# A change to a kernel

A Trainium2 kernel in raw Bass. Each change is traced through the code before it is run; then its result is given, and at the end why.

## The inputs

From the reference program:

~~~python
D_MODEL = 2048
BATCH = 1
SEQ = 256
DEPTH = 2
N_MIXERS = 2
GRID_W = 64
NORM_EPS = 1e-6
MLSTM_HEADS = 4
MLSTM_V_DIM = D_MODEL // MLSTM_HEADS
MLSTM_QK_DIM = MLSTM_V_DIM // 2
MLSTM_CHUNK = 128
MLSTM_F_BIAS_LO = 3.0
MLSTM_F_BIAS_HI = 6.0
MLSTM_IN = 2 * MLSTM_HEADS * MLSTM_QK_DIM + 2 * MLSTM_HEADS * MLSTM_V_DIM + 4 * MLSTM_HEADS
ATTN_HEAD_DIM = 128
ATTN_Q_HEADS = D_MODEL // ATTN_HEAD_DIM
ATTN_KV_HEADS = 4
ATTN_GROUPS = ATTN_Q_HEADS // ATTN_KV_HEADS
ATTN_Q_BLOCK = 128
ROPE_THETA = 10000.0
ATTN_IN = (ATTN_Q_HEADS + 2 * ATTN_KV_HEADS) * ATTN_HEAD_DIM
PEER_HEADS = 8
PEER_N_KEYS = 128
PEER_EXPERTS = PEER_N_KEYS ** 2
PEER_TOPK = 16
PEER_QUERY_DIM = 256
PEER_HALF = PEER_QUERY_DIM // 2
PEER_TOKEN_BLOCK = 128
PEER_V_SCALE = PEER_HEADS ** -0.5
kernel_name = "hybrid_mlstm_axialgqa_peer_encoder"
_drawn_inputs = setup_inputs
def setup_inputs(seed: int = 0) -> dict:
    key = jax.random.key(seed)
    ks = jax.random.split(key, 17)
    n_a = (DEPTH + N_MIXERS - 1) // N_MIXERS
    n_b = DEPTH // N_MIXERS
    f32 = jnp.float32
    nrm = lambda k, shape, scale: jax.random.normal(k, shape, f32) * scale
    gain = lambda k, shape: 1.0 + 0.05 * jax.random.normal(k, shape, f32)
    nq = ATTN_Q_HEADS * ATTN_HEAD_DIM
    f_bias = jnp.linspace(MLSTM_F_BIAS_LO, MLSTM_F_BIAS_HI, MLSTM_HEADS, dtype=f32)
    base = jnp.array([0.0, 1.0, 0.0, 1.0], f32)[:, None] * f_bias[None, :]
    return {
        'x': nrm(ks[0], (BATCH, SEQ, D_MODEL), 1.0),
        'ln_mix': gain(ks[1], (DEPTH, D_MODEL)),
        'ln_ffn': gain(ks[2], (DEPTH, D_MODEL)),
        'mlstm_w_in': nrm(ks[3], (n_a, D_MODEL, MLSTM_IN), D_MODEL ** -0.5),
        'mlstm_gate_bias': base[None] + nrm(ks[4], (n_a, 4, MLSTM_HEADS), 0.1),
        'mlstm_head_norm': gain(ks[5], (n_a, MLSTM_HEADS, MLSTM_V_DIM)),
        'mlstm_w_out': nrm(ks[6], (n_a, MLSTM_HEADS * MLSTM_V_DIM, D_MODEL), (MLSTM_HEADS * MLSTM_V_DIM) ** -0.5),
        'attn_w_in': nrm(ks[7], (n_b, D_MODEL, ATTN_IN), D_MODEL ** -0.5),
        'attn_q_norm': gain(ks[8], (n_b, ATTN_HEAD_DIM)),
        'attn_k_norm': gain(ks[9], (n_b, ATTN_HEAD_DIM)),
        'attn_w_out': nrm(ks[10], (n_b, nq, D_MODEL), nq ** -0.5),
        'peer_wq': nrm(ks[11], (DEPTH, D_MODEL, PEER_HEADS * PEER_QUERY_DIM), D_MODEL ** -0.5),
        'peer_k1': nrm(ks[12], (DEPTH, PEER_N_KEYS, PEER_HALF), PEER_HALF ** -0.5),
        'peer_k2': nrm(ks[13], (DEPTH, PEER_N_KEYS, PEER_HALF), PEER_HALF ** -0.5),
        'peer_u': nrm(ks[14], (DEPTH, PEER_EXPERTS, D_MODEL), D_MODEL ** -0.5),
        'peer_v': nrm(ks[15], (DEPTH, PEER_EXPERTS, D_MODEL), PEER_V_SCALE),
    }
def setup_inputs(seed=0):
    import zlib
    import numpy as np
    out = dict(_drawn_inputs(seed))
    spreads = {}
    factors = {'attn_q_norm': 4.857, 'attn_k_norm': 4.643}
    for name, (base, spread) in spreads.items():
        noise = np.random.default_rng([zlib.crc32(name.encode()), seed]).standard_normal(out[name].shape)
        drawn = base * np.exp(spread * noise) if base else spread * noise
        out[name] = __import__('jax').numpy.asarray(drawn.astype(out[name].dtype))
    for name, factor in factors.items():
        out[name] = (out[name] * factor).astype(out[name].dtype)
    return out
~~~

## The kernel

This version passes the check below. Parts that the changes do not touch are left out, as marked.

~~~python
import concourse.bass as bass
from concourse import mybir
from contextlib import ExitStack
import numpy as np
F32 = mybir.dt.float32
F32R = mybir.dt.float32r
U32 = mybir.dt.uint32
ALU = mybir.AluOpType
ACT = mybir.ActivationFunctionType
AX = mybir.AxisListType
P = 128
GRID_W = 64
# ... lines 13 to 17 left out
C_ID, C_IOTA, C_POW = 0, 128, 256
# ... lines 19 to 55 left out
class Steps:
    def __init__(self, eng, sem):
        self.eng, self.sem, self.n, self.loop = eng, sem, 0, 0
    def did(self, ins):
        self.n += 1
        ins.then_inc(self.sem, 1)
        return self.loop + self.n
    def need(self, count):
        self.eng.wait_ge(self.sem, count)
def trunk_kernel(nc, consts, x, ln_mix, ln_ffn, m_w_in, m_gate_bias, m_head_norm, m_w_out,
                 a_w_in, a_q_norm, a_k_norm, a_w_out, wq, k1T, k2T, u0_tab, u1_tab, vd0_tab, vd1_tab, vg0_tab, vg1_tab, out):
    D = x.shape[-1]
    KT = D // P
    NB = x.shape[1] // P
# ... lines 70 to 76 left out
    HEADS = wq.shape[1]
    TOPK = 16
    CH = 512
    QK = KT // 4
    SLOT = QK * CH
    RING = 12
    NU = 12
    ND, NG = 3, 6
    DENSE = 1024
    UNITS = NB * HEADS
    assert SLOT == D and NB == 2 and T == 256 and M_V == CH and DH == P
    with ExitStack() as ctx:
# ... lines 89 to 94 left out
        def parts_in(name, cols, host, at=0):
            return nc.alloc_sbuf_tensor_at(name, [P, cols], F32R, offset=placed[host] + 4 * at)
        def sem(name):
            return ctx.enter_context(nc.semaphore(name))
# ... lines 99 to 105 left out
        gain = sb("gain", D)
        bias = sb("bias", 16)
# ... lines 108 to 115 left out
        numbers = const[:, C_IOTA:C_IOTA + P]
        gelu_c = const[:, C_GELU:C_GELU + 1]
        xb = [x_sb[:, b * D:(b + 1) * D] for b in range(NB)]
        ring = [ring_sb[:, s * SLOT:(s + 1) * SLOT] for s in range(RING)]
# ... lines 120 to 124 left out
        attn_lo = parts_in("attn_lo", KT * T, "arena", 3 * NB * D)[:, :].rearrange("p (k t) -> p k t", t=T)
        w_gate_parts = parts_in("w_gate_parts", 2 * KT * 16, "ring_sb", 11 * SLOT)
        w_gate_hi, w_gate_lo = (w_gate_parts[:, i * KT * 16:(i + 1) * KT * 16] for i in range(2))
        gatesT = ring[10][0:16, 0:T]
        xn = [arena[:, b * D:(b + 1) * D] for b in range(NB)]
        yT = arena[:, 2 * D:4 * D].rearrange("p (k t) -> p k t", t=T)
        ssq, ms, rstd = small[:, 0:2], small[:, 8:10], small[:, 16:18]
        ssq4 = small[:, 24:32]
        u_tab, vd_tab, vg_tab = [u0_tab, u1_tab], [vd0_tab, vd1_tab], [vg0_tab, vg1_tab]
        banks = [ctx.enter_context(nc.psum_tensor(f"bank{i}", [P, CH], F32)) for i in range(8)]
        acc, trb, mis = banks[0:4], banks[4:6], banks[6:8]
# ... lines 136 to 139 left out
        ssq_ready, ms_ready, rstd_ready, xn_ready = sem("ssq_ready"), sem("ms_ready"), sem("rstd_ready"), sem("xn_ready")
# ... lines 141 to 164 left out
        rq_full, rq_out, sc_full, sc_out = (sem(n) for n in ("rq_full", "rq_out", "sc_full", "sc_out"))
        top_ready, gexp_ready, idx_ready = (sem(n) for n in ("top_ready", "gexp_ready", "idx_ready"))
        idx_first_ready = sem("idx_first_ready")
        u_landed = [sem(f"u_landed{s}") for s in range(NU)]
# ... lines 169 to 174 stand in the diff
        keys_landed = [sem(f"keys_landed{j}") for j in range(4)]
        bank_done = sem("bank_done")
        gates_ready = sem("gates_ready")
        x_out, stored = sem("x_out"), sem("stored")
        mproj = arena[:, 0:3 * NB * D].rearrange("p (b n) -> p b n", b=NB)
# ... lines 180 to 185 left out
        m_PT = ring[11].rearrange("p (h s t) -> p h s t", h=M_HEADS, s=NB)
# ... lines 187 to 193 left out
        h_junk = ring[10][:, 0:CH]
        h_bank = [acc[0], acc[1], mis[0], mis[1]]
# ... lines 196 to 207 left out
        a_kT = ring[10][:, 0:A_KV * T].rearrange("p (k t) -> p k t", t=T)
        a_P = [ring[11][:, i * 512:(i + 1) * 512].rearrange("p (b s) -> p b s", b=NB) for i in range(2)]
        a_PT = [ring[11][:, 1024 + i * 512:1024 + (i + 1) * 512].rearrange("p (s t) -> p s t", s=NB) for i in range(2)]
# ... lines 211 to 217 left out
        wq_odd = [arena[:, (4 + i) * D:(5 + i) * D].rearrange("p (k n) -> p k n", n=2 * P) for i in range(2)]
        wq_even = [wq_more[:, i * D:(i + 1) * D].rearrange("p (k n) -> p k n", n=2 * P) for i in range(2)]
# ... lines 220 to 235 left out
        w_all = [gate_rows[:, b * P:(b + 1) * P] for b in range(NB)]
        dots = [tile(16), tile(16)]
        e_x2, e_t, e_th, e_p = (tile(16) for i in range(4))
        picks_T = q_T[:, 0:3 * P]
        LAYER_TILES = UNITS * TOPK
        PICKS = HEADS * TOPK
        assert PICKS == P
        rows_1 = actT_sb[:, 0:D]
# ... lines 244 to 257 stand in the diff
        wq0_slot = [ring[2 * FIRST_QUERY_SLOT + i].rearrange("p (k n) -> p k n", n=2 * P) for i in range(2)]
        GR = {}
        n_groups = 0
# ... lines 261 to 273 left out
        def wait_groups(eng, first, n):
            for par in range(2):
                last = max((g for g in range(first, first + n) if g % 2 == par), default=None)
                if last is not None:
                    eng.wait_ge(tr_out[par], last // 2 + 1)
        def copy_group(eng, copy, g, dst, cols=512, rows=P):
            eng.wait_ge(tr_full[g % 2], g // 2 + 1)
            src = trb[g % 2][0:rows, 0:cols]
# ... lines 282 to 290 left out
        def copy_y(eng, copy, l, c, b):
            copy_group(eng, copy, y_group(l, c, b), yT[:, 4 * c:4 * c + 4, b * P:(b + 1) * P])
# ... lines 293 to 331 left out
        def queries_at(u):
            at = {7 + 2 * i: (u + 2, i) for i in range(4)} if u + 2 < HEADS else {}
# ... lines 334 to 337 left out
        def scored_head(u):
            return u + 1 if u < HEADS - 1 else None
# ... lines 340 to 345 left out
        def settle(eng):
            eng.sem_inc(waits_passed["pool" if eng is pool_engine[0] else "dve"], 1)
# ... lines 348 to 350 left out
        def _(sp):
            sp.dma_start(xb[0][:, 0:CH], x[0, 0:P, 0:CH]).then_inc(x0_first_in, 16)
            def load_quarter(w, columns, dst, j, landed=w_landed):
                sp.dma_start(dst.rearrange("p (k n) -> p k n", n=CH),
                             w[j * CH:(j + 1) * CH, columns].rearrange("(k p) n -> p k n", p=P)).then_inc(landed[j], 16)
            def load_chunks(w, first, n, column=0, skip=0):
                with sp.Fori(skip, n) as c:
                    for j in range(4):
                        sp.wait_ge(w_used, c * 4 + (4 * first + j + 1))
                        load_quarter(w, bass.ds(c * CH + column * CH, CH), ring[2 * j], j)
            def load_queries(l):
                keys = [k1T, k2T]
                for i in range(2):
                    if l:
                        sp.wait_ge(sc_out, HEADS + 1)
                    sp.dma_start(keysT[:, i * P:(i + 1) * P], keys[i][l]).then_inc(keys_in, 16)
                rows = wq.rearrange("l h p n -> (l h p) n")
                def load(h, slots, landed):
                    for i in range(2):
                        sp.dma_start(slots[i].rearrange("p k n -> p (k n)"),
                                     rows[bass.ds(h * P + l * HEADS * P, P), i * SLOT:(i + 1) * SLOT]).then_inc(landed[i], 16)
                load(0, wq0_slot, wq0_landed)
                for h in range(1, HEADS):
                    if h > 2:
                        sp.wait_ge(rq_full, h + l * (HEADS + 1))
                    if h % 2:
                        load(h, wq_odd, wq_odd_landed)
                    else:
                        load(h, wq_even, wq_even_landed)
# ... lines 380 to 386 stand in the diff
                                 vd_tab[l][2 * p:2 * p + 2].rearrange("i p n -> p i n")).then_inc(vd_landed[p % ND], 16)
                    if l == 0 and p in KEYS_BEHIND:
                        j = KEYS_BEHIND.index(p)
                        sp.wait_ge(vd_used, 24 + 8 * j)
                        load_quarter(a_w_in[0], slice(4 * CH, 5 * CH), w_raw(16, j), j, keys_landed)
                        sp.sem_inc(w_landed[j], 16)
            KEYS_BEHIND = [28 + 8 * j for j in range(4)]
            load_quarter(m_w_in[0], slice(0, CH), ring[0], 0)
            sp.dma_start(xb[0][:, CH:D], x[0, 0:P, CH:D]).then_inc(x_in[0], 16)
            sp.dma_start(gain[:, CH:D], ln_mix[0, CH:D].partition_broadcast(P)).then_inc(gain_in, 16)
            load_quarter(m_w_in[0], slice(0, CH), ring[2], 1)
            sp.dma_start(xb[1], x[0, P:2 * P, :]).then_inc(x_in[1], 16)
            for j in range(2, 4):
                load_quarter(m_w_in[0], slice(0, CH), ring[2 * j], j)
            load_chunks(m_w_in[0], *W_CH["m_in"], skip=1)
            load_chunks(m_w_out[0], *W_CH["m_out"])
            sp.wait_ge(h_ready, 8)
            load_queries(0)
            for i, g in enumerate((a_q_norm, a_k_norm)):
                sp.dma_start(qkgain[:, i * P:(i + 1) * P], g[0].partition_broadcast(P)).then_inc(qkg_in, 16)
            load_dense(0)
            sp.wait_ge(vd_used, D_PAIRS - 1)
            load_quarter(a_w_in[0], slice(5 * CH, 6 * CH), w_raw(17, 0), 0)
            sp.wait_ge(vg_added, NB * PICKS)
            load_quarter(a_w_in[0], slice(5 * CH, 6 * CH), w_raw(17, 1), 1)
            for j in range(2, 4):
                sp.wait_ge(w_used, 4 * 17 + j + 1)
                load_quarter(a_w_in[0], slice(5 * CH, 6 * CH), w_raw(17, j), j)
            load_chunks(a_w_in[0], W_CH["a_in"][0] + 2, 4)
            load_chunks(a_w_out[0], *W_CH["a_out"])
            sp.wait_ge(o_full, A_HEADS)
            load_queries(1)
            load_dense(1)
            for b in range(NB):
                sp.wait_ge(vg_added, 2 * NB * PICKS - 1 + b)
                sp.dma_start(out[0, b * P:(b + 1) * P, DENSE:D], xb[b][:, DENSE:D]).then_inc(stored, 16)
            for b in range(NB):
                for n in range(2):
                    sp.wait_ge(x_out, 2 * NB + 2 * b + n + 1)
                    sp.dma_start(out[0, b * P:(b + 1) * P, n * CH:(n + 1) * CH],
                                 xb[b][:, n * CH:(n + 1) * CH]).then_inc(stored, 16)
            sp.wait_ge(stored, 16 * 6)
        @block.gpsimd
        def _(pool):
            pool_engine[0] = pool
            minus_half = const[:, C_POW:C_POW + 8]
            def first_rows():
                for b in range(NB):
                    for q in range(4):
# ... lines 436 to 438 left out
                        elif (b, q) == (0, 1):
                            pool.wait_ge(x_in[0], 16)
                            pool.wait_ge(gain_in, 16)
                        elif q == 0:
                            pool.wait_ge(x_in[1], 16)
                        cols = slice(q * CH, (q + 1) * CH)
                        nc.gpsimd.tensor_tensor(xn[b][:, cols], xb[b][:, cols], gain[:, cols],
                                                ALU.mult).then_inc(first_y_ready if q < 3 else xn_ready, 1)
            def rsqrt_of(out_, in_, n):
                return nc.gpsimd.tensor_tensor(out_, in_, minus_half[:, 0:n], ALU.pow)
            def norm(s, blocks=range(NB)):
# ... lines 450 to 455 stand in the diff
                    gu = l * UNITS + u
                    if u == 0:
                        pool.wait_ge(idx_first_ready, l + 1)
                    for k in range(TOPK):
                        i = u * TOPK + k
                        if k == (8 if u == 0 else 0):
                            pool.wait_ge(idx_ready, gu + 1)
                        col = (u % HEADS) * TOPK + k
                        rows_at = idx_first[:, k:k + 1] if i < 8 else idx_all[u // HEADS][:, col:col + 1]
                        if i < 8 and i % 2 == 0:
                            pool.wait_ge(w_used, quarters - 3 + i // 2)
                        if i == FIRST_QUERY_SLOT:
                            norm(2 * l + 1, [1])
# ... lines 469 to 487 stand in the diff
                    out=g_slot[j % NG], out_offset=None, in_=vg_tab[l],
                    in_offset=bass.IndirectOffsetOnAxis(ap=idx_all[b][:, p:p + 1], axis=0),
# ... lines 490 to 495 stand in the diff
            pool.wait_ge(consts_in, 16)
            norm(0)
            for b in range(NB):
# ... lines 499 to 509 left out
        def _(act):
            st = Steps(act, act_done)
# ... lines 512 to 514 left out
            def load_gain(i):
                act.dma_start(gain[:, :], gains[i].partition_broadcast(P)).then_inc(gain_in, 16)
            def square(s, b):
# ... lines 518 to 521 left out
                else:
                    act.wait_ge(vg_added, (s // 2) * NB * PICKS)
                    act.wait_ge(x_out, 2 * (NB * (s // 2 - 1) + b + 1))
                junk = arena[:, (4 + b) * D:(5 + b) * D] if s == 0 else xn[b]
                nc.scalar.activation(junk, xb[b], ACT.Square, accum_out=ssq[:, b:b + 1]).then_inc(ssq_ready, 1)
            def square_part(l, c, b):
# ... lines 528 to 531 left out
                nc.scalar.activation(sq_junk, xb[b][:, c * CH:(c + 1) * CH], ACT.Square,
                                     accum_out=ssq4[:, 4 * b + c:4 * b + c + 1]).then_inc(ssq4_ready, 1)
# ... lines 534 to 559 left out
            act.dma_start(gain[:, 0:CH], gains[0][0:CH].partition_broadcast(P)).then_inc(gain_first_in, 16)
# ... lines 561 to 567 left out
            act.dma_start(bias[:, :], m_gate_bias[0].rearrange("t h -> (t h)").partition_broadcast(P)).then_inc(wg_in, 16)
# ... lines 569 to 577 left out
            act.wait_ge(xn_ready, 2)
# ... lines 579 to 609 left out
            for i in range(16):
                nc.scalar.activation(m_D(i), m_D(i), ACT.Exp,
                                     bias=m_negM[:, i:i + 1]).then_inc(decay_ready, 1)
# ... lines 613 to 618 left out
            for i in range(8):
# ... lines 620 to 622 left out
                if i:
                    st.need(st.n)
                st.did(nc.scalar.activation(h_junk, h_bank[i % 4][:, :], ACT.Square, accum_out=h_ssq[:, i:i + 1]))
# ... lines 626 to 640 left out
            def peer(l):
                def router_query(h, blocks=slice(0, NB)):
                    n = h + (l * (HEADS + 1) + 1) if blocks != slice(0, 1) else l * (HEADS + 1)
                    lo, hi = blocks.start, blocks.stop
                    act.wait_ge(rq_full, n + 1)
                    q_t = [t.rearrange("p (s t) -> p s t", s=2)[:, :, lo * P:hi * P] for t in (q_T[:, :], mis[0][:, :])]
                    nc.scalar.copy(*q_t).then_inc(rq_out, 1)
                def router_scores(h, blocks=slice(0, NB)):
                    n = h + (l * (HEADS + 1) + 1) if blocks != slice(0, 1) else l * (HEADS + 1)
# ... lines 650 to 652 left out
                    for b in range(lo, hi):
                        dst = scur[:, :] if (h, hi) == (0, 1) else scores_bh[:, b, h * (2 * P):(h + 1) * (2 * P)]
                        last = nc.scalar.activation(dst, mis[1][:, b * 2 * P:(b + 1) * 2 * P], ACT.Copy,
                                                    scale=rstd[:, b:b + 1])
                    last.then_inc(sc_out, 1)
                def gate_exp(gu):
                    act.wait_ge(top_ready, gu + 1)
                    nc.scalar.activation(g_exp[:, :], c_top[:, :], ACT.Exp, bias=negmax[:, :],
                                         accum_out=g_sum[:, :]).then_inc(gexp_ready, 1)
                def picks_copied(b):
                    if b:
# ... lines 664 to 681 stand in the diff
                    dst = experts_W[b].rearrange("p (i t) -> p t i", t=P)[:, GROUP * g:GROUP * (g + 1), :]
                    copy(dst, mis[g % 2][:, :].rearrange("p (t i) -> p t i", i=P)).then_inc(wb_out, 1)
                def unit(u):
                    gu = l * UNITS + u
                    head, (query_copy_at, _, scores_copy_at) = scored_head(u), scored_at(u)
                    for k in range(TOPK):
                        i = u * TOPK + k
                        if k == choice_at(u)[1] + 1 and u < UNITS - 1:
                            gate_exp(gu + 1)
                        if k == 0:
                            act.wait_ge(gates_ready, gu + 1)
                        if i == HEADS * TOPK + 1:
# ... lines 694 to 700 stand in the diff
                        n = st.did(nc.scalar.activation(e_t[:, c], e_x2[:, c], ACT.Identity, bias=gelu_c,
                                                        scale=GELU_C * GELU_A))
                        st.need(n)
                        n = st.did(nc.scalar.activation(e_th[:, c], d[:, c], ACT.Tanh, scale=e_t[:, c]))
                        st.need(n)
                        nc.scalar.activation(w_all[u // HEADS][:, at:at + 1], e_th[:, c], ACT.Identity,
                                             bias=e_p[:, c], scale=e_p[:, c]).then_inc(weight_done, 1)
# ... lines 708 to 713 left out
                        g, odd = divmod(i - HEADS * TOPK - 2, 2)
                        if 0 <= g < GROUPS and not odd:
                            onehot_group(0, g)
                        g, odd = divmod(i - HEADS * TOPK - 5, 2)
                        if 0 <= g < GROUPS and not odd:
# ... lines 719 to 725 left out
                square_part(l, 3, 1)
                copy_y(act, copy, l, 3, 1)
                router_query(0, slice(1, 2))
                for u in range(UNITS):
# ... lines 730 to 739 stand in the diff
            for b in range(NB):
                square(2, b)
            hi_weights(act, 16, [3])
            hi_groups(act, copy, "n2", range(8))
            act.wait_ge(xn_ready, 6)
            load_gain(4)
            def square_heads(c, n):
                if n:
                    act.wait_ge(msq_ready, n)
                for b in range(NB):
# ... lines 750 to 753 left out
                    nc.scalar.activation(a_sq[:, b * CH:(b + 1) * CH], acc[2 * (c % 2) + b][:, :],
# ... lines 755 to 773 left out
            def exponents(h):
# ... lines 775 to 777 left out
                for b in range(NB):
                    nc.scalar.activation(a_P[h % 2][:, b, :], mis[h % 2][:, b * T:(b + 1) * T], ACT.Exp,
                                         bias=a_nmx[:, 2 * (h % 2) + b:2 * (h % 2) + b + 1],
                                         scale=q_scale(1 + h // 4, b, h % 4),
                                         accum_out=a_sum[:, 2 * (h % 2) + b:2 * (h % 2) + b + 1]).then_inc(ap_ready, 1)
# ... lines 783 to 820 left out
        def _(pe):
            mm, tp = nc.tensor.matmul, nc.tensor.transpose
# ... lines 823 to 833 left out
            def first_rows(groups):
                for g in groups:
# ... lines 836 to 838 left out
                    else:
                        pe.wait_ge(xn_ready, b + 1)
# ... lines 841 to 1011 left out
            def heads_between(c, j):
# ... lines 1013 to 1025 left out
                for i in range(8):
# ... lines 1027 to 1030 left out
                    for s in range(NB):
                        last = mm(h_bank[i % 4][:, :], m_PT[:, head, s, b * P:(b + 1) * P],
# ... lines 1033 to 1058 left out
            def peer(l):
                def picks_transposed(b):
                    at = GR[f"t{l}"] + b
                    pe.wait_ge(weight_done, (l * UNITS + (b + 1) * HEADS) * TOPK)
                    wait_bank(pe, at)
                    for i, src in enumerate((pair_all[b][:, 0:P], pair_all[b][:, P:2 * P], w_all[b][:, :])):
                        last = tp(trb[at % 2][:, i * P:(i + 1) * P], src, ident)
                    last.then_inc(tr_full[at % 2], 1)
                def weights_group(b, g):
                    done = (2 * l + b) * GROUPS + g
                    if b == 0:
                        pe.wait_ge(onehot_act, l * (GROUPS + GROUPS // 2) + g + 1)
                    elif g % 2:
                        pe.wait_ge(onehot_act, l * (GROUPS + GROUPS // 2) + GROUPS + g // 2 + 1)
                    else:
                        pe.wait_ge(onehot_dve, l * (GROUPS // 2) + g // 2 + 1)
                    pe.wait_ge(weighted_ready, done + 1)
# ... lines 1076 to 1082 stand in the diff
                    pe.wait_ge(wb_out, (2 * l + 2) * GROUPS)
                    for p in range(D_PAIRS):
                        pe.wait_ge(vd_landed[p % ND], 16 * uses(p, l, ND, D_PAIRS))
                        for i in range(2):
                            e = 2 * p + i
                            for b in range(NB):
                                for n in range(2):
                                    last = mm(acc[2 * b + n][:, :], experts_W[b][:, e * P:(e + 1) * P],
                                              d_slot[p % ND][:, i * DENSE + n * CH:i * DENSE + (n + 1) * CH],
# ... lines 1092 to 1094 left out
                        last.then_inc(vd_used, 1)
                def unit(u):
                    gu = l * UNITS + u
                    for k in range(TOPK):
# ... lines 1099 to 1105 stand in the diff
                        if scored:
                            router_scores(l, scored_head(u))
                first_router(l, 1, (0, 1, 2))
                y_transposes(l, 3, 1)
                first_router(l, 1, (3,))
                router_scores(l, 0, (1,))
                for u in range(HEADS):
                    unit(u)
                picks_transposed(0)
                pe.wait_ge(sc_out, (l + 1) * (HEADS + 1))
                for g in range(GROUPS):
                    weights_group(0, g)
                picks_transposed(1)
                for g in range(GROUPS):
# ... lines 1120 to 1132 left out
            def a_scores(h):
                if h >= 2:
                    pe.wait_ge(ap_ready, 2 * (h - 1))
                for b in range(NB):
                    last = mm(mis[h % 2][:, b * T:(b + 1) * T], a_qT[:, h, b * P:(b + 1) * P],
# ... lines 1138 to 1182 left out
            def keys_first(quarter):
# ... lines 1184 to 1188 left out
                pe.wait_ge(xn_ready, 5)
# ... lines 1190 to 1203 left out
                pe.wait_ge(xn_ready, 6)
# ... lines 1205 to 1242 left out
        def _(dve):
            v = nc.vector
            st = Steps(dve, dve_done)
            did, need = st.did, st.need
            copy = v.tensor_copy
            def norm_ms(s, b):
                dve.wait_ge(ssq_ready, s + b + 1)
                v.tensor_scalar(ms[:, b:b + 1], ssq[:, b:b + 1], 1.0 / D, EPS, ALU.mult, ALU.add).then_inc(ms_ready, 1)
            def norm_rows(s, b, gain_no):
                dve.wait_ge(rstd_ready, 2 * s + b + 1)
                dve.wait_ge(gain_in, 16 * (gain_no + 1))
                v.scalar_tensor_tensor(out=xn[b], in0=xb[b], scalar=rstd[:, b:b + 1], in1=gain[:, :],
                                       op0=ALU.mult, op1=ALU.mult).then_inc(xn_ready, 1)
# ... lines 1256 to 1259 left out
            def first_eight(l):
                dve.wait_ge(sc_out, l * (HEADS + 1) + 1)
# ... lines 1262 to 1334 left out
            def chosen(gu):
                dve.wait_ge(top_ready, gu + 1)
# ... lines 1337 to 1352 left out
                dve.wait_ge(gexp_ready, gu + 1)
                need(did(v.reciprocal(g_rec[:, :], g_sum[:, :])))
                if gu > 1:
                    dve.wait_ge(weight_done, (gu - 1) * TOPK)
                v.tensor_scalar(gates[gu % 2][:, :], g_exp[:, :], g_rec[:, :], 0.5, ALU.mult,
                                ALU.mult).then_inc(gates_ready, 1)
            def add_output(first, l, split=None):
                stage, gain_no = 2 * l + 1, 2 * l + 2
                def add_part(c, b):
# ... lines 1362 to 1366 left out
                    v.tensor_tensor(xb[b][:, cols], acc[2 * (c % 2) + b][:, :], xb[b][:, cols], ALU.add).then_inc(acc_out, 1)
                    dve.wait_ge(acc_out, 4 + 2 * (first + c) + b + 1)
                    v.tensor_tensor(xn[b][:, cols], xb[b][:, cols], gain[:, cols], ALU.mult).then_inc(y_ready, 1)
                def mean_square(b):
                    dve.wait_ge(ssq4_ready, 8 * l + 6 + b + 1)
                    need(did(v.tensor_reduce(ssq[:, b:b + 1], ssq4[:, 4 * b:4 * b + 4], AX.X, ALU.add)))
                    v.tensor_scalar(ms[:, b:b + 1], ssq[:, b:b + 1], 1.0 / D, EPS, ALU.mult, ALU.add).then_inc(ms_ready, 1)
# ... lines 1374 to 1389 left out
            def scale_block(l, b):
# ... lines 1391 to 1394 left out
                v.tensor_scalar(rows_1 if b else xn[0], xn[b], rstd[:, b:b + 1], None, ALU.mult).then_inc(xn_ready, 1)
# ... lines 1396 to 1412 left out
            copy(gatesT[:, :], mis[0][0:16, 0:T]).then_inc(gT_ready, 1)
# ... lines 1414 to 1443 left out
            v.tensor_tensor(w4(ga), g_i, w4(mis[1]), ALU.subtract).then_inc(a_ready, 1)
# ... lines 1445 to 1509 left out
            for b in range(NB):
                did(v.tensor_tensor(m_o[:, b, 0:FIRST_HEADS], m_o[:, b, 0:FIRST_HEADS], gain[:, 0:FIRST_HEADS], ALU.mult))
            gated = st.n
# ... lines 1513 to 1534 left out
            for b in range(NB):
                did(v.tensor_tensor(m_o[:, b, FIRST_HEADS:], m_o[:, b, FIRST_HEADS:], gain[:, FIRST_HEADS:], ALU.mult))
            lo_groups(dve, "h", [1])
            need(st.n)
# ... lines 1539 to 1550 left out
                        lo_weights(dve, c + 2, range(3))
                return split
            add_output(12, 0, split_next(15))
            def peer(l):
# ... lines 1555 to 1570 stand in the diff
                    j = added[0]
                    added[0] += 1
                    b, p = G_ORDER[j]
                    dve.wait_ge(vg_landed[j % NG], 16 * uses(j, l, NG, NB * PICKS))
                    if l * NB * PICKS + j >= NB:
                        dve.wait_ge(vg_added, l * NB * PICKS + j - NB + 1)
                    if j < NB:
                        dve.wait_ge(weight_done, (l + 1) * LAYER_TILES)
                    v.scalar_tensor_tensor(out=xb[b][:, DENSE:D], in0=g_slot[j % NG], scalar=w_all[b][:, p:p + 1],
                                           in1=xb[b][:, DENSE:D], op0=ALU.mult, op1=ALU.add).then_inc(vg_added, 1)
                def unit(u):
                    gu, b, more = l * UNITS + u, u // HEADS, u < UNITS - 1
                    def expert(k):
                        i = u * TOPK + k
                        dve.wait_ge(u_landed[i % NU], 16 * uses(i, l, NU, LAYER_TILES))
                        v.tensor_tensor_reduce(ring[i % NU], ring[i % NU], rows[b], 1.0, 0.0, ALU.mult, ALU.add,
                                               dots[u % 2][:, k:k + 1]).then_inc(dot_done, 1)
                    values_at, pairs_at, chosen_at = choice_at(u)
                    if u % HEADS == 0:
                        dve.wait_ge(xn_ready, 2 * (2 * l + 1) + b + 1)
# ... lines 1591 to 1597 stand in the diff
                            head = min(u + 1, HEADS - 1)
                            pairs = side_top(l, u + 1, l * (HEADS + 1) + head + 2)
                        if more and k == pairs_at:
                            pair_top(gu + 1, pairs)
                        if more and k == chosen_at:
                            chosen(gu + 1)
                        g, odd = divmod(u * TOPK + k - HEADS * TOPK - 3, 2)
                        if 0 <= g < GROUPS and not odd:
                            if g == 0:
                                wait_groups(dve, GR[f"t{l}"], 1)
                            weighted_group(0, g)
# ... lines 1609 to 1614 stand in the diff
                        add_value()
                while added[0] < NB * PICKS:
                    if l == 0 and added[0] in KEYS_SPLIT:
                        lo_weights(dve, 16, [KEYS_SPLIT.index(added[0])])
                    add_value()
                for b in range(NB):
                    for n in range(2):
# ... lines 1622 to 1625 left out
                        cols = slice(n * CH, (n + 1) * CH)
                        v.tensor_tensor(xb[b][:, cols], acc[2 * b + n][:, :], xb[b][:, cols], ALU.add).then_inc(x_out, 1)
# ... lines 1628 to 1635 left out
            for half, ready in ((slice(0, D // 2), n2_half_ready), (slice(D // 2, D), xn_ready)):
                v.scalar_tensor_tensor(out=xn[1][:, half], in0=xb[1][:, half], scalar=rstd[:, 1:2], in1=gain[:, half],
# ... lines 1638 to 1651 left out
            HC = CH // DH
# ... lines 1653 to 1658 left out
            def rotate_products(c, n, b, i):
# ... lines 1660 to 1667 left out
                v.tensor_tensor(t2[:, :, :, 1], x2[:, :, :, 0],
                                s2[:, :, 1].unsqueeze(1).to_broadcast([P, HC, 64]), ALU.mult).then_inc(acc_out, 1)
# ... lines 1670 to 1811 left out
~~~

## The check

Each version is built for the chip and then run in the instruction-level simulator with its race detector on. The run must end, and the outputs must be finite and agree with the reference within bounds. A version can fail by a data race, a semaphore race, a deadlock, NaN or inf, wrong values, a read of memory that it has not written, or a refusal by the build. The simulator fills memory that was never written with NaN and refuses most reads of bytes that still belong to an earlier tile.

## Change 1, to the kernel above

~~~diff
--- before.py
+++ after.py
@@ -169,6 +169,7 @@
         vd_landed = [sem(f"vd_landed{s}") for s in range(ND)]
         vg_landed = [sem(f"vg_landed{s}") for s in range(NG)]
         dot_done, weight_done = sem("dot_done"), sem("weight_done")
+        product_ready, dot_summed = sem("product_ready"), sem("dot_summed")
         onehot_act, onehot_dve, weighted_ready = sem("onehot_act"), sem("onehot_dve"), sem("weighted_ready")
         wb_full, wb_out = sem("wb_full"), sem("wb_out")
         vd_used, vg_added = sem("vd_used"), sem("vg_added")
@@ -244,14 +245,40 @@
         experts_W = [arena[:, 0:P * P], ring_sb[:, 0:P * P]]
         GROUP = 4
         GROUPS = P // GROUP
-        onehot_2 = [gain[:, i * CH:(i + 1) * CH].rearrange("p (t e) -> p t e", e=P) for i in range(2)]
-        weighted_1 = [gain[:, (2 + i) * CH:(3 + i) * CH].rearrange("p (t e) -> p t e", e=P) for i in range(2)]
+        spread = [gain[:, i * CH:(i + 1) * CH].rearrange("p (t e) -> p t e", e=P) for i in range(4)]
+        spread += [rows_1[:, i * CH:(i + 1) * CH].rearrange("p (t e) -> p t e", e=P) for i in range(4)]
+        onehot_2, weighted_1 = spread[0::2], spread[1::2]
+        DEPTH = [2, 4]
+        def wait_spread(eng, l, b, g):
+            if g >= DEPTH[b]:
+                eng.wait_ge(wb_full, (2 * l + b) * GROUPS + g - DEPTH[b] + 1)
+            elif b or l:
+                eng.wait_ge(wb_full, (2 * l + b) * GROUPS)
         d_slot = [ring[8 + i] for i in range(ND)]
         g_slot = ([actT_sb[:, D + i * DENSE:D + (i + 1) * DENSE] for i in range(2)]
                   + [ring[11][:, i * DENSE:(i + 1) * DENSE] for i in range(2)]
                   + [actT_sb[:, i * DENSE:(i + 1) * DENSE] for i in range(2)])
         G_ORDER = [(j % NB, j // NB) for j in range(NB * PICKS)]
+        G_EARLY = 12
+        G_SLOT = [j % 4 if j < G_EARLY else (j - G_EARLY) % NG for j in range(NB * PICKS)]
+        G_USE = [G_SLOT[:j].count(G_SLOT[j]) for j in range(NB * PICKS)]
+        G_BEFORE = [max([-1] + [i for i in range(j) if G_SLOT[i] == G_SLOT[j]]) for j in range(NB * PICKS)]
+        def value_landed(l, j):
+            return 16 * (l * G_SLOT.count(G_SLOT[j]) + G_USE[j] + 1)
         D_PAIRS = P // 2
+        POOL_K = (4, 11)
+        def pooled(i):
+            return i >= TOPK and i % TOPK in POOL_K
+        def pool_dots(i):
+            return sum(pooled(t) for t in range(i + 1))
+        def dve_dots(i):
+            return i + 1 - pool_dots(i)
+        POOL_DOTS, DVE_DOTS = pool_dots(LAYER_TILES - 1), dve_dots(LAYER_TILES - 1)
+        def wait_dot(eng, l, i):
+            if pooled(i):
+                eng.wait_ge(dot_summed, l * POOL_DOTS + pool_dots(i))
+            else:
+                eng.wait_ge(dot_done, l * DVE_DOTS + dve_dots(i))
         def uses(i, l, slots, per_layer):
             return l * sum(1 for t in range(per_layer) if t % slots == i % slots) + i // slots + 1
         FIRST_QUERY_SLOT = 5
@@ -380,7 +407,7 @@
             def load_dense(l):
                 for p in range(D_PAIRS):
                     if p < ND:
-                        sp.wait_ge(dot_done, l * LAYER_TILES + LAYER_TILES - 8 + p + 1)
+                        wait_dot(sp, l, LAYER_TILES - 8 + p)
                     else:
                         sp.wait_ge(vd_used, l * D_PAIRS + p - ND + 1)
                     sp.dma_start(d_slot[p % ND].rearrange("p (i n) -> p i n", n=DENSE),
@@ -450,6 +477,13 @@
                 for b in blocks:
                     pool.wait_ge(ms_ready, 2 * s + b + 1)
                     rsqrt_of(rstd[:, b:b + 1], ms[:, b:b + 1], 1).then_inc(rstd_ready, 1)
+            PRODUCT_BEHIND = 8
+            def product(l, i):
+                b = i // (HEADS * TOPK)
+                pool.wait_ge(xn_ready, 2 * (2 * l + 1) + b + 1)
+                pool.wait_ge(u_landed[i % NU], 16 * uses(i, l, NU, LAYER_TILES))
+                nc.gpsimd.tensor_tensor(ring[i % NU], ring[i % NU], rows_1 if b else xn[0],
+                                        ALU.mult).then_inc(product_ready, 1)
             def gathers(l):
                 quarters = 4 + 4 * (M_CHUNKS if l == 0 else ALL_CHUNKS)
                 for u in range(UNITS):
@@ -469,27 +503,32 @@
                         if i == 2 * FIRST_QUERY_SLOT:
                             pool.wait_ge(rq_full, l * (HEADS + 1) + 2)
                         if i >= NU:
-                            pool.wait_ge(dot_done, l * LAYER_TILES + i - NU + 1)
+                            wait_dot(pool, l, i - NU)
                         nc.gpsimd.indirect_dma_start(
                             out=ring[i % NU], out_offset=None, in_=u_tab[l],
                             in_offset=bass.IndirectOffsetOnAxis(ap=rows_at, axis=0),
                         ).then_inc(u_landed[i % NU], 16)
+                        if pooled(i - PRODUCT_BEHIND):
+                            product(l, i - PRODUCT_BEHIND)
             def values(l, j):
                 b, p = G_ORDER[j]
                 if j < 2:
                     pool.wait_ge(idx_ready, (l + 1) * UNITS)
                 elif j < 4:
-                    pool.wait_ge(dot_done, l * LAYER_TILES + LAYER_TILES - NU + 8)
-                elif j < NG:
-                    pool.wait_ge(dot_done, (l + 1) * LAYER_TILES)
-                else:
-                    pool.wait_ge(vg_added, l * NB * PICKS + j - NG + 1)
+                    wait_dot(pool, l, LAYER_TILES - NU + 7)
+                if j == G_EARLY + 4:
+                    pool.wait_ge(wb_full, (2 * l + 2) * GROUPS)
+                if G_BEFORE[j] >= 0:
+                    pool.wait_ge(vg_added, l * NB * PICKS + G_BEFORE[j] + 1)
                 nc.gpsimd.indirect_dma_start(
-                    out=g_slot[j % NG], out_offset=None, in_=vg_tab[l],
+                    out=g_slot[G_SLOT[j]], out_offset=None, in_=vg_tab[l],
                     in_offset=bass.IndirectOffsetOnAxis(ap=idx_all[b][:, p:p + 1], axis=0),
-                ).then_inc(vg_landed[j % NG], 16)
+                ).then_inc(vg_landed[G_SLOT[j]], 16)
             def experts(l):
                 gathers(l)
+                for i in range(LAYER_TILES - PRODUCT_BEHIND, LAYER_TILES):
+                    if pooled(i):
+                        product(l, i)
                 for j in range(NB * PICKS):
                     values(l, j)
             first_rows()
@@ -664,18 +703,17 @@
                         act.wait_ge(wb_full, (2 * l + 1) * GROUPS)
                     copy_group(act, copy, GR[f"t{l}"] + b, picks_T[:, :], cols=3 * P)
                 def onehot_group(b, g):
-                    done = (2 * l + b) * GROUPS + g
-                    if done >= 2:
-                        act.wait_ge(wb_full, done - 1)
-                    if g == 0 or b:
+                    wait_spread(act, l, b, g)
+                    if g < 2:
                         at = GR[f"t{l}"] + b
                         act.wait_ge(tr_out[at % 2], at // 2 + 1)
+                    rows = onehot_2[g % DEPTH[b]]
                     for j in range(GROUP):
                         t = GROUP * g + j
-                        st.did(nc.scalar.activation(onehot_2[g % 2][:, j, :], numbers, ACT.Abs,
+                        st.did(nc.scalar.activation(rows[:, j, :], numbers, ACT.Abs,
                                                     bias=picks_T[:, P + t:P + t + 1], scale=-1.0))
                     st.need(st.n)
-                    nc.scalar.activation(onehot_2[g % 2], onehot_2[g % 2], ACT.Relu, bias=1.0,
+                    nc.scalar.activation(rows, rows, ACT.Relu, bias=1.0,
                                          scale=-1.0).then_inc(onehot_act, 1)
                 def weights_group(b, g):
                     act.wait_ge(wb_full, (2 * l + b) * GROUPS + g + 1)
@@ -694,7 +732,11 @@
                             picks_copied(0)
                         c, d = slice(k, k + 1), dots[u % 2]
                         at = (u % HEADS) * TOPK + k
-                        act.wait_ge(dot_done, gu * TOPK + k + 1)
+                        if pooled(i):
+                            act.wait_ge(product_ready, l * POOL_DOTS + pool_dots(i))
+                            nc.scalar.activation(ring[i % NU], ring[i % NU], ACT.Copy,
+                                                 accum_out=d[:, c]).then_inc(dot_summed, 1)
+                        wait_dot(act, l, i)
                         n = st.did(nc.scalar.activation(e_x2[:, c], d[:, c], ACT.Square))
                         st.did(nc.scalar.activation(e_p[:, c], gates[gu % 2][:, c], ACT.Copy, scale=d[:, c]))
                         st.need(n)
@@ -730,10 +772,11 @@
                     unit(u)
                 picks_copied(1)
                 onehot_group(1, 1)
+                onehot_group(1, 3)
                 for g in range(GROUPS):
                     weights_group(1, g)
-                    if g % 2 and g + 2 < GROUPS:
-                        onehot_group(1, g + 2)
+                    if g % 2 and g + 4 < GROUPS:
+                        onehot_group(1, g + 4)
             peer(0)
             load_gain(3)
             hi_weights(act, 16, range(3))
@@ -1076,7 +1119,8 @@
                     if done >= 2:
                         pe.wait_ge(wb_out, done - 1)
                     for j in range(GROUP):
-                        last = mm(mis[g % 2][:, j * P:(j + 1) * P], onehot_2[g % 2][:, j, :], weighted_1[g % 2][:, j, :],
+                        last = mm(mis[g % 2][:, j * P:(j + 1) * P], onehot_2[g % DEPTH[b]][:, j, :],
+                                  weighted_1[g % DEPTH[b]][:, j, :],
                                   start=True, stop=True, skip_group_check=True)
                     last.then_inc(wb_full, 1)
                 def dense():
@@ -1099,7 +1143,7 @@
                         routed = k in queries_at(u)
                         scored = scored_head(u) is not None and k == scored_at(u)[1]
                         if (routed or scored) and (u, k) > (0, 0):
-                            pe.wait_ge(dot_done, gu * TOPK + k)
+                            pe.wait_ge(dot_done, l * DVE_DOTS + dve_dots(u * TOPK + k - 1))
                         if routed:
                             head, part = queries_at(u)[k]
                             router(l, head, parts=[ROUTER_PARTS[part]])
@@ -1555,28 +1599,26 @@
                 added = [0]
                 rows = [xn[0], rows_1]
                 def weighted_group(b, g):
-                    at = (2 * l + b) * GROUPS + g
-                    if at >= 2:
-                        dve.wait_ge(wb_full, at - 1)
+                    wait_spread(dve, l, b, g)
                     for j in range(GROUP):
                         t = GROUP * g + j
-                        last = v.tensor_scalar(weighted_1[g % 2][:, j, :], numbers, picks_T[:, t:t + 1],
+                        last = v.tensor_scalar(weighted_1[g % DEPTH[b]][:, j, :], numbers, picks_T[:, t:t + 1],
                                                picks_T[:, 2 * P + t:2 * P + t + 1], ALU.is_equal, ALU.mult)
                     last.then_inc(weighted_ready, 1)
                     if b == 1 and g % 2 == 0:
-                        v.tensor_tensor(onehot_2[0], numbers.unsqueeze(1).to_broadcast([P, GROUP, P]),
+                        v.tensor_tensor(onehot_2[g % DEPTH[b]], numbers.unsqueeze(1).to_broadcast([P, GROUP, P]),
                                         picks_T[:, P + GROUP * g:P + GROUP * (g + 1)].unsqueeze(2).to_broadcast([P, GROUP, P]),
                                         ALU.is_equal).then_inc(onehot_dve, 1)
                 def add_value():
                     j = added[0]
                     added[0] += 1
                     b, p = G_ORDER[j]
-                    dve.wait_ge(vg_landed[j % NG], 16 * uses(j, l, NG, NB * PICKS))
+                    dve.wait_ge(vg_landed[G_SLOT[j]], value_landed(l, j))
                     if l * NB * PICKS + j >= NB:
                         dve.wait_ge(vg_added, l * NB * PICKS + j - NB + 1)
                     if j < NB:
                         dve.wait_ge(weight_done, (l + 1) * LAYER_TILES)
-                    v.scalar_tensor_tensor(out=xb[b][:, DENSE:D], in0=g_slot[j % NG], scalar=w_all[b][:, p:p + 1],
+                    v.scalar_tensor_tensor(out=xb[b][:, DENSE:D], in0=g_slot[G_SLOT[j]], scalar=w_all[b][:, p:p + 1],
                                            in1=xb[b][:, DENSE:D], op0=ALU.mult, op1=ALU.add).then_inc(vg_added, 1)
                 def unit(u):
                     gu, b, more = l * UNITS + u, u // HEADS, u < UNITS - 1
@@ -1591,7 +1633,8 @@
                     if gu > 1:
                         dve.wait_ge(weight_done, (gu - 1) * TOPK)
                     for k in range(TOPK):
-                        expert(k)
+                        if not pooled(u * TOPK + k):
+                            expert(k)
                         if u == HEADS - 1 and k == 8:
                             scale_block(l, 1)
                         if more and k == values_at:
@@ -1609,6 +1652,7 @@
                 for u in range(UNITS):
                     unit(u)
                 wait_groups(dve, GR[f"t{l}"] + 1, 1)
+                dve.wait_ge(product_ready, (l + 1) * POOL_DOTS)
                 for g in range(GROUPS):
                     weighted_group(1, g)
                     if g % 4 == 3:
~~~

### Trace

1. The hunks in order.
 - Semaphores `product_ready` and `dot_summed` are added.
 - `spread` makes eight 512-column pieces, four in `gain` and four in `rows_1`. `DEPTH`, `wait_spread`, `G_SLOT`, `G_USE`, `G_BEFORE`, `value_landed`, `pooled`, `wait_dot` and their counts are new.
 - `load_dense` waits through `wait_dot`.
 - Pool gains `product`. Gathers wait through `wait_dot`, and `values` gets a new slot order and new waits.
 - ACT `onehot_group` uses the new depth. ACT also sums pooled tiles into `dots`, and issues one-hot groups four ahead for block 1.
 - PE indexes the new pieces, and its pacing wait counts DVE dots.
 - DVE `weighted_group`, `add_value` and `unit` follow, with a `product_ready` wait before block 1's groups.

2. Counts. `pooled(i)` needs i >= 16 and k in (4, 11), so units 1..15 give `POOL_DOTS` = 30 and `DVE_DOTS` = 226. Pool's `product` runs once per pooled tile. In `gathers` it runs for i-8 = 20, 27, ..., 244 (at i = 28, 35, ..., 252). The tail `range(248, 256)` adds 251. That is 30, none twice. ACT increments `dot_summed` 30 times, and DVE runs `expert` on the other 226. Layer 1's offsets of 30 and 226 match.

3. One pooled tile, i = 20, slot 8. Gather 20 waits for dot 8. After gather 28, Pool waits `u_landed[8]` >= 16*2 and multiplies in place. ACT waits `product_ready` >= 1, then runs Copy with `accum_out=d[:, c]` and increments `dot_summed`. Gather 32, the next into slot 8, calls `wait_dot(pool, l, 20)`, which is `dot_summed` >= 1. So the slot is overwritten only after ACT finished, and no later DMA can add to `u_landed[8]` while it is awaited.

4. Is the accumulator read stale? ACT's next reads take `d[:, c]` as input and as `scale`. The Trainium skill (VectorE page) warns that a ScalarE accumulator output used as the next op's `scale` is stale with no semaphore between. Here `wait_dot(act, l, i)` stands between and waits `dot_summed` at exactly the new count. Closed. Rewriting a column of `dots` two units later follows ACT's own reads, whose results `st.need` awaited. The last ACT op of that tile also reads only `e_th` and `e_p`.

5. Legality. Pool's `tensor_tensor` has only SBUF operands, the kind `first_rows` already uses. ACT Copy reads and writes SBUF. `accum_out` is the mechanism used with Square and Exp. In-place output covers the same elements. No PSUM reaches Pool.

6. Operands of the product. Block 0 reads `xn[0]` after `xn_ready` >= 3 (layer 0) and block 1 reads `rows_1` after >= 4, the thresholds DVE's `unit` uses. Layer 1 gives 7 and 8. `experts_W[0]` overwrites `xn[0]` only from ACT's unit 8 on. The last block-0 product is 123, which ACT has summed by then. Closed.

7. Can the pooled tiles deadlock? Gather 16u+16 needs unit u+1's `idx_ready`, made by DVE in unit u. ACT issues unit u+1's `gate_exp` at k = `choice_at(u)[1] + 1`. Tile k = 11 of unit u is multiplied only after gather 16u+19, so ACT's wait for that product needs unit u+1's `idx_ready`. The `gate_exp` precedes the dot wait of its k. The lines of `choice_at` are left out, so this is not fully closed. Unit 0, which uses `idx_first` and a special start, is excluded by `i >= TOPK`. For tile k = 4, gather 16u+12 belongs to the same unit and needs only dot 16u.

8. Block-0 groups under the new lag. DVE's `weighted_group(0, g)` at index t = 131+2g needs group g-2, which needs ACT's one-hot group g-2 at t-5 and copies no later than t-6. If a pooled k = 11 tile lies at or before t-5, then t is k >= 16, already in the next unit, so `chosen` has been issued and Pool can pass. If k = 4, gather k = 12 needs dot k = 0, which is behind. No cycle.

9. Ring ends. `load_dense` waits for tiles 248, 249 and 250 (slots 8, 9, 10). None is pooled, and the first count is 249-29 = 220. Values j = 2, 3 write `ring[11]`. Its last tile is 251, pooled, so the wait is `dot_summed` = 30. Pool issues product 251 in the tail before `values(l, 0)`, so Pool does not block itself. `experts_W[1]` covers slots 0..7; its copies follow ACT's wait for all 256 dots.

10. `spread` reuse. Block 0 uses only `gain` with depth 2, and its wait is the old `done-1`, or 64 at the start of layer 1. Block 1's g < 4 waits for all of block 0, and g >= 4 waits for base+g-3, meaning group g-4 is finished. ACT writes groups 1, 3, then 5 after g = 1 (needs base+2, just met), up to 31 after g = 27: sixteen groups. PE's `onehot_act` counts match. DVE's even groups use `onehot_2[0]` and `onehot_2[2]`, ACT's odd ones `onehot_2[1]` and `onehot_2[3]`, so writers stay disjoint.

11. Does any reader of `rows_1` remain when it is overwritten? ACT's `onehot_group(1, 3)` follows waits on all DVE dots and all ACT sums, hence all products. DVE's `weighted_group(1, 2)` follows `product_ready` >= (l+1)*30 for Pool. DVE's own reads are covered by `wait_groups` on the second transpose, which ACT copies only after every dot. `onehot_group(1, 3)` skips the `tr_out` wait, but group 1 on the same engine has waited for it. Closed.

12. Value slots. j = 0..11 cycle slots 0..3; from 12 on, (j-12)%6. Slots 4 and 5, which are `rows_1`, first appear at j = 16, behind `wb_full` >= (2l+2)*32. DVE adds eight values during the groups, then the rest. j = 12 waits `vg_added` >= 9, reachable once DVE's groups end, and PE finishes its groups without values past 7. Landed totals are 44 for slots 0..3 and 40 for slots 4, 5, summing to 256. `value_landed` carries them into layer 1.

13. PE pacing. The `dve_dots(u * TOPK + k - 1)` counts are reachable, since DVE skips pooled tiles without waiting. The printed uses of `dot_done` are all converted.

14. Weighing. No fault is found. The riskiest new access is ACT's read of a freshly accumulated `d[:, c]`, closed by `wait_dot(act, l, i)`; `rows_1` reuse is closed by the `product_ready` wait and the `wb_full` wait at j = 16. The remaining doubt is the cycle of step 7, if a hidden `choice_at` is late. The forecast is a pass.

Verdict before the run: it passes the check (chance of passing: 82 in 100).

### Result

The version passed the check. It also gave the right result on a Trainium2 chip.

## Why change 1 passed

A near version deadlocked:

~~~text
DeadlockException: Deadlock detected!
simulate(): machine quiescent with 17 timeline(s) still parked — deadlock:
  core 0 I-14179: parked on SemWait { wait: SyncWait { sync_type: semaphore, id: 212, ant_name: Some("onehot_dve"), wait_mode: sem_ge_imm, wait_value: Some(11), wait_reg: None }, receive_overhead_ns: 12 }
  core 0 I-1740: parked on SemWait { wait: SyncWait { sync_type: semaphore, id: 214, ant_name: Some("wb_full"), wait_mode: sem_ge_imm, wait_value: Some(64), wait_reg: None }, receive_overhead_ns: 8 }
[cut]
~~~

From that version to this one:

~~~diff
--- before.py
+++ after.py
@@ -260,4 +260,10 @@
                   + [actT_sb[:, i * DENSE:(i + 1) * DENSE] for i in range(2)])
         G_ORDER = [(j % NB, j // NB) for j in range(NB * PICKS)]
+        G_EARLY = 12
+        G_SLOT = [j % 4 if j < G_EARLY else (j - G_EARLY) % NG for j in range(NB * PICKS)]
+        G_USE = [G_SLOT[:j].count(G_SLOT[j]) for j in range(NB * PICKS)]
+        G_BEFORE = [max([-1] + [i for i in range(j) if G_SLOT[i] == G_SLOT[j]]) for j in range(NB * PICKS)]
+        def value_landed(l, j):
+            return 16 * (l * G_SLOT.count(G_SLOT[j]) + G_USE[j] + 1)
         D_PAIRS = P // 2
         POOL_K = (4, 11)
@@ -511,12 +517,12 @@
                 elif j < 4:
                     wait_dot(pool, l, LAYER_TILES - NU + 7)
-                elif j < NG:
+                if j == G_EARLY + 4:
                     pool.wait_ge(wb_full, (2 * l + 2) * GROUPS)
-                else:
-                    pool.wait_ge(vg_added, l * NB * PICKS + j - NG + 1)
+                if G_BEFORE[j] >= 0:
+                    pool.wait_ge(vg_added, l * NB * PICKS + G_BEFORE[j] + 1)
                 nc.gpsimd.indirect_dma_start(
-                    out=g_slot[j % NG], out_offset=None, in_=vg_tab[l],
+                    out=g_slot[G_SLOT[j]], out_offset=None, in_=vg_tab[l],
                     in_offset=bass.IndirectOffsetOnAxis(ap=idx_all[b][:, p:p + 1], axis=0),
-                ).then_inc(vg_landed[j % NG], 16)
+                ).then_inc(vg_landed[G_SLOT[j]], 16)
             def experts(l):
                 gathers(l)
@@ -1608,10 +1614,10 @@
                     added[0] += 1
                     b, p = G_ORDER[j]
-                    dve.wait_ge(vg_landed[j % NG], 16 * uses(j, l, NG, NB * PICKS))
+                    dve.wait_ge(vg_landed[G_SLOT[j]], value_landed(l, j))
                     if l * NB * PICKS + j >= NB:
                         dve.wait_ge(vg_added, l * NB * PICKS + j - NB + 1)
                     if j < NB:
                         dve.wait_ge(weight_done, (l + 1) * LAYER_TILES)
-                    v.scalar_tensor_tensor(out=xb[b][:, DENSE:D], in0=g_slot[j % NG], scalar=w_all[b][:, p:p + 1],
+                    v.scalar_tensor_tensor(out=xb[b][:, DENSE:D], in0=g_slot[G_SLOT[j]], scalar=w_all[b][:, p:p + 1],
                                            in1=xb[b][:, DENSE:D], op0=ALU.mult, op1=ALU.add).then_inc(vg_added, 1)
                 def unit(u):
~~~

The easiest break is between the expert-value gathers and block 1's weight groups. Slots 4 and 5 of `g_slot` lie in the columns of `rows_1` that hold `spread[4:8]`, so the code fills them only after `wb_full` >= 64 in layer 0. Yet DVE adds values while it builds those groups, at `if g % 4 == 3:`, for j = 0..7.

The near version used `j % NG`. Value 4, due after g = 19, then sat in slot 4, and Pool waited for `wb_full` 64 (I-1740). DVE likely stopped at `vg_landed[4]`; the printed part does not name that wait. It had made even groups 0..18, which is 10 increments of `onehot_dve`. PE's group 20 needs 20//2 + 1 = 11, the value at which I-14179 is parked. PE therefore never reached `wb_full` 64.

Here `G_SLOT` keeps j = 0..11 in slots 0..3. Values 4..7 wait only for `vg_added` 1..4 through `G_BEFORE`, and the adds after g = 3, 7, 11 and 15 supply those. The `wb_full` wait moves to `if j == G_EARLY + 4:`, j = 16, the first value in slot 4. By then the groups need no further value. `value_landed` counts each slot's real uses, so DVE waits for the right landing. The rule comes from the code: a gather that waits for all groups must not feed an add that a later group follows. The message confirms it.

The trace in hindsight. Step 12 decided it: slots 4 and 5 first appear at j = 16, while the groups need only values up to 7. It did not spell out the waits of j = 4..7, which are `vg_added` 1..4; step 14 ranked the accumulator read above this place. The counts hold on recount: 30 pooled and 226 DVE dots, 220 for tile 248, and 44 and 40 uses per slot, 256 in all. Step 7 rested on the left-out `choice_at`, while step 12 rested on printed lines: `if g % 4 == 3:` stands in the diff, and its `add_value()` in the kernel listing. The pass settles that no cycle exists there in the simulator, and the chip run gave the right result.

To carry over. When a buffer's slots are moved onto memory that a running phase still uses, list which slot each item consumed inside that phase takes. Check that none of those fills waits for the end of the phase.
